# A change to a kernel

A Trainium2 kernel in raw Bass. Each change is traced through the code before it is run; then its result is given, and at the end why.

## The inputs

From the reference program:

~~~python
D_MODEL = 1024
BATCH = 1
SEQ = 512
DEPTH = 1
HEAD_DIM = 64
RWKV_HEADS = 16
RWKV_DIM = RWKV_HEADS * HEAD_DIM
DECAY_LORA = 64
AAA_LORA = 64
GATE_LORA = 160
GN_EPS = HEAD_DIM * 1e-5
RWKV_IN = 3 * RWKV_DIM + DECAY_LORA + AAA_LORA + GATE_LORA
DIL_GROUPS = ((128, 1), (512, 4), (2048, 16))
HEADS_PER_GROUP = 4
ATTN_HEADS = 3 * HEADS_PER_GROUP
ATTN_DIM = ATTN_HEADS * HEAD_DIM
ATTN_OUT_DIM = HEADS_PER_GROUP * HEAD_DIM
IN_SPLITS = (RWKV_DIM, RWKV_DIM, RWKV_DIM, DECAY_LORA, AAA_LORA, GATE_LORA,
             ATTN_DIM, ATTN_DIM, ATTN_DIM, D_MODEL, D_MODEL)
N_IN = RWKV_IN + 3 * ATTN_DIM + 2 * D_MODEL
MEM_LEN = 256
XATTN_HEADS = 4
XATTN_HEAD_DIM = D_MODEL // XATTN_HEADS
FFN_DIM = 4 * D_MODEL
NORM_EPS = 1e-6
DEPTH_2 = 2
F_WIDTH = D_MODEL
F_GROUP_DIM = 128
F_GROUPS = F_WIDTH // F_GROUP_DIM
RET_HEADS = 4
RET_DK = D_MODEL // RET_HEADS
RET_DV = D_MODEL // RET_HEADS
RET_QK = RET_HEADS * RET_DK
RET_V = RET_HEADS * RET_DV
CHUNK = 128
N_MOD = 6
def setup_inputs(seed=0):
    out = dict(first_inputs(seed))
    for name, value in second_inputs(seed + 1).items():
        if name != "x":
            out[name + "_2"] = value
    return out
def setup_inputs(seed=0):
    import zlib
    import numpy as np
    out = dict(_drawn_inputs(seed))
    spreads = {}
    factors = {'norm_mix_g': 3.945,
     'w2': 3.452,
     'a0': 4.133,
     'k_k': 5.35,
     'k_a': 3.173,
     'gn_w': 8.0,
     'gn_b': 8.0,
     'norm_x_g': 8.0,
     'norm_mem_g': 8.0,
     'norm_ffn_g': 3.089,
     'norm1_g_2': 7.319,
     'norm2_g_2': 6.045,
     'conv_b_2': 6.457,
     'final_g_2': 2.843}
    for name, (base, spread) in spreads.items():
        noise = np.random.default_rng([zlib.crc32(name.encode()), seed]).standard_normal(out[name].shape)
        drawn = base * np.exp(spread * noise) if base else spread * noise
        out[name] = __import__('jax').numpy.asarray(drawn.astype(out[name].dtype))
    for name, factor in factors.items():
        out[name] = (out[name] * factor).astype(out[name].dtype)
    return out
~~~

## The kernel

This version passes the check below. Parts that the changes do not touch are left out, as marked.

~~~python
import itertools
from contextlib import ExitStack
import numpy as np
import concourse.bass as bass
from concourse import mybir
P = 128
F32 = mybir.dt.float32
F32R = mybir.dt.float32r
ALU = mybir.AluOpType
ACT = mybir.ActivationFunctionType
AX_X = mybir.AxisListType.X
D = 1024
S = 512
M = 256
KT = D // P
TC = S // P
CH = 64
# ... lines 18 to 25 left out
AHEAD = 3
# ... lines 27 to 58 left out
        self.tiles, self.stages, self.source, self.conv, self.splits, self.gates = [], {}, [], [], {}, {}
# ... lines 60 to 114 left out
    def split(self, name, buf, n, free_after, but=0):
        self.splits[name] = (len(self.conv), len(self.conv) + n)
# ... lines 117 to 119 left out
        self.splits[name] = (len(self.conv), len(self.conv) + 2 * KT)
# ... lines 121 to 123 left out
def make_plan():
    p = Plan()
    p.split("n_mix", "A1", 8, None)
    for half in range(2):
        p.plain(f"qk{half}", "w_in_attn", 0, 768 * half, 6)
        p.token_major(f"v{half}", "w_in_attn", 0, 1536 + 384 * half, 384, TC)
# ... lines 130 to 156 left out
    before = "x_out"
# ... lines 158 to 161 left out
        before = f"down{c}"
    for l in range(LAYERS):
        p.split_halves(f"n1_{l}", "A1", "up3" if l == 0 else f"ff_in{l - 1}_2")
# ... lines 165 to 178 left out
        before = f"ret_out{l}"
# ... lines 180 to 186 left out
def build_program(nc, plan, ap, out):
    tiles, stages, conv, splits = plan.tiles, plan.stages, plan.conv, plan.splits
# ... lines 189 to 202 left out
    with ctx:
# ... lines 204 to 436 left out
            late = 1 if name == "Y" and p + 1 < PAIRS else 0
            eng.wait_ge(sem("rw_made"), STEP_NO[name, p] + 1 - early + late)
        def slot_of(name, p):
            return psum[:, 3:5, :] if STEP_NO[name, p] % 2 else psum[:, 5:7, :]
        def in_columns(name, p, w):
            return slot_of(name, p)[:, :, 0:4 * w].rearrange("p b (d s) -> p b d s", s=w)
        def by_token(x):
            return x.rearrange("p d h s -> p h d s")
        def by_head(x):
            return x.rearrange("p (d r) s -> p r d s", r=2)
        HALVES = slice(0, CH), slice(CH, P)
        def state(c):
            return SC_[:, c, :] if c > 1 else NP_[:, 0, :]
        def by_chunk(a):
            return a.rearrange("p (c t) -> p c t", t=CH)
        SIDE = [(n, 0) for n in ("zw", "za", "kb")]
        for p in range(PAIRS + 1):
            for n, q in (("bo", p), ("ty", p - 1), ("ks", p + 1), ("zg", p - 1), ("kb", p + 1)):
                if 0 <= q < PAIRS:
                    SIDE.append((n, q))
        SIDE_AT = {}
        for n, key in enumerate(SIDE):
            SIDE_AT[key] = n
        def side_free(eng, name, p):
            if SIDE_AT[name, p]:
                eng.wait_ge(sem("side_emptied"), SIDE_AT[name, p])
        def side_made(eng, name, p):
            eng.wait_ge(sem("side_made"), sum(1 for n, _ in SIDE[:SIDE_AT[name, p] + 1] if n != "kb"))
        def rsqrt(n):
            return stats[:, n % 2, :]
        def beside(p):
            if p + 2 < PAIRS:
                return list(range(*stages[f"rkv{p + 2}"]))
            t = stages["gate_a"][0] + 4 * (p + 2 - PAIRS)
            return list(range(t, t + 4))
        NORMS = ["mix", "mem", "x", "ffn", "final", "n2_0", "n1_1", "n2_1", "out"]
        CLOSED = {"final": f"down{len(chunks_of(FF1)) - 1}"}
        for l in range(LAYERS):
            CLOSED[f"n2_{l}"] = f"out{l}"
            CLOSED["out" if l == LAYERS - 1 else f"n1_{l + 1}"] = f"ff_out{l}_{len(chunks_of(FF2)) - 1}"
        FULL = KT - TAIL
        def squares_before(name):
            return sum(FULL + 2 * TAIL if n in CLOSED else KT for n in NORMS[:NORMS.index(name)])
        def half_square(name, j, h):
            return squares_before(name) + FULL + TAIL * h + j - FULL
        def half_tile(name, j):
            return TAIL * list(CLOSED).index(name) + j - FULL
        LATE_AT, STAT_AT, CAST_AT = (1, 3, 5), 7, (0, 2, KT - 1)
        def half_cols(h):
            return slice(W2 * h, W2 * (h + 1))
        def late_at(name):
            return (1, 3, 4) if name == "out" else LATE_AT
        def stat_at(name):
            return 6 if name == "out" else STAT_AT
        def split_source(q, cols):
            if conv[q][3] == slice(0, S):
                return tmp[:, q % 2, cols]
            return normalised_half(q)
        def normalised_half(q):
            return banks[5 + q % 2][:, 0:W2]
        def half_bank(h):
            return banks[7 if h else 4]
# ... lines 499 to 505 stand in the diff
        REQUESTS = [(None, TC)]
        REQUESTS += [(stages["rkv0"][1] - 1, 2 * TC, 3)]
        for p in range(PAIRS):
            last = stages[f"rkv{p + 1}"][1] - 1 if p + 1 < PAIRS else stages["gate_a"][0] + 3
            REQUESTS += [(last, 2 * TC)] * (p > 0) + [(last, 2 * TC, 3)] * (p + 1 < PAIRS)
        REQUESTS += [(stages["gate_a"][1] - 1, 2 * TC)]
        REQUESTS += [(stages["mix_out"][0] + 4, M // P), (stages["mem_k"][0] + 4, TC), (stages["up0"][0] + 2, TC, 2)]
        REQUESTS += half_requests("final")
        for l in range(LAYERS):
            if l:
                REQUESTS += half_requests(f"n1_{l}")
            for hd in range(XH):
                before = f"ret_k{l}_{hd + 1}" if hd + 1 < XH else f"ret_g{l}_{hd}"
                REQUESTS += [(stages[before][1] - 1, TC, AHEAD + (hd + 1 == XH))]
            REQUESTS += half_requests(f"n2_{l}")
        REQUESTS += half_requests("out")
        POOL_FROM = 5
        LAST_INVERSE = tmp[:, 0, half_cols(0)]
        X_PARTS = [(0, 1), (1, 2), (2, 4), (4, 6), (6, 8)]
        @block.sync
        def _(sp):
            first_up = min(u for u, _, _ in tiles[stages["up0"][0]]["blocks"])
            for u in range(n_units):
                n = u - first_up - 3 - ADA_LATE
                for i in (ada_units(n) if 0 <= n < ADA_SPAN else ()):
                    if i == 0:
                        sp.wait_ge(sem("x_done"), 1)
                    if i >= 4:
                        sp.wait_ge(sem("ada_used"), i - 3)
                    sp.dma_start(ADA_W[:, i % 4, :], ap["ada"][i]).then_inc(sem(f"ada_landed{i % 4}"), 16)
                if u == 2:
                    sp.wait_ge(sem(f"ld_x{len(X_PARTS) - 1}"), 16)
                if u == 3:
                    sp.dma_start(table[:, 256:TTOTAL], ap["table"][:, 256:TTOTAL]).then_inc(sem("ld_masks"), 16)
                    sp.dma_start(DIST, ap["dist"]).then_inc(sem("ld_dist"), 16)
                k = u % RAWS
                if u >= RAWS:
                    low_made(sp, u - RAWS)
                if u == 0:
                    sp.dma_start(params[:, 0:KT], ap["params"][:, 0:KT]).then_inc(sem("ld_gain"), 16)
                sp.dma_start(w_raw[:, k, :], ap["weights"][u]).then_inc(sem(f"w_landed{k}"), 16)
                for i in ((2,), (3, 4))[u] if u < 2 else ():
                    a, b = X_PARTS[i]
                    sp.dma_start(H[:, a:b, :], ap["x"][:, a:b, :]).then_inc(sem(f"ld_x{i}"), 16)
                if u == 2:
                    sp.dma_start(table[:, 0:256], ap["table"][:, 0:256]).then_inc(sem("ld_table"), 16)
                    sp.dma_start(params[:, KT:PTOTAL], ap["params"][:, KT:PTOTAL]).then_inc(sem("ld_params"), 16)
            pieces = [(0, 0, 4), (0, 4, 8), (1, 0, 2), (1, 2, 4), (1, 4, POOL_FROM)]
            for h, j0, j1 in pieces:
                sp.wait_ge(sem("y_done"), KT * h + j1)
                sp.dma_start(out[:, j0:j1, half_cols(h)], H[:, j0:j1, half_cols(h)]).then_inc(sem("stored"), 16)
            sp.wait_ge(sem("stored"), 16 * len(pieces))
            sp.wait_ge(sem("stored_last"), 16 * 2)
        @block.gpsimd
        def _(pool):
            done = [0]
            def low_weights(end):
                for u in range(done[0], min(end, n_units)):
                    if u in BY_VECTOR:
                        continue
                    k = u % RING
                    pool.wait_ge(sem("w_high" if u else "first_high"), u + 1)
# ... lines 568 to 583 left out
            for r, (t, cols, *ahead) in enumerate(REQUESTS):
                ahead = ahead[0] if ahead else AHEAD
                low_weights(max(u for u, _, _ in tiles[t]["blocks"]) + 1 + ahead if t is not None else AHEAD)
# ... lines 587 to 597 left out
        def _(pe):
            seen = {"low": 0, "weights": 0}
            def tile(t, first_conv, n=S, only=None, half=None, norm=None, scaled=True, inside=None):
                T = tiles[t]
                if T["previous"] is not None and not only and half != 1:
                    evacuated(pe, T["previous"])
                if norm and half == 1 and not only:
                    pe.wait_ge(sem("half_taken"), half_tile(norm, t - stages[CLOSED[norm]][0]) + 1)
                cols = slice(0, n) if half is None else half_cols(half)
                late = KT if conv[first_conv][3] == half_cols(0) and half != 0 else 0
                src = acts[T["src"]] if scaled else acts["A2"]
                dst = banks[bank_of(t)]
                for i, (u, col, k) in enumerate(T["blocks"]):
                    if only is not None and i != only:
# ... lines 612 to 614 left out
                    elif u + 1 > seen["weights"]:
# ... lines 616 to 620 left out
                    elif made > seen["low"]:
# ... lines 622 to 642 left out
                    if last_block[u] == (t, i) and not last and half != 0:
                        mm.then_inc(sem("unit_used"), 1)
                if last and half != 0:
                    mm.then_inc(sem("tile_done"), 1)
                elif last and norm:
# ... lines 648 to 666 left out
                pe.wait_ge(sem("sq_used"), s)
                pe.wait_ge(sem("stats_ready"), requests[0])
                chunks, o = range(TC // 2 * h, TC // 2 * (h + 1)), half_bank(h)
                for c in chunks:
                    nc.tensor.matmul(o[:, c:c + 1], square_sum[:, c * P:(c + 1) * P], ones[:, 0:1],
                                     start=(c == chunks[0]), stop=False, skip_group_check=True)
                pe.wait_ge(sem("sq_ready"), s + 1)
                for c in chunks:
                    mm = nc.tensor.matmul(o[:, c:c + 1], squares[:, s % 2, c * P:(c + 1) * P], ones[:, 0:1],
                                          start=False, stop=True, skip_group_check=True)
                mm.then_inc(sem("sq_used"), 1)
            def sum_first_half(name):
                pe.wait_ge(sem("sq_used"), half_square(name, KT - 1, 0) + 1)
                pe.wait_ge(sem("stats_ready"), requests[0])
                for c in range(TC // 2):
                    mm = nc.tensor.matmul(half_bank(0)[:, c:c + 1], square_sum[:, c * P:(c + 1) * P], ones[:, 0:1],
                                          start=(c == 0), stop=True, skip_group_check=True)
                if name == "final":
                    pe.wait_ge(sem("scaled_sq_used"), FULL + TAIL)
                    for c in range(TC // 2):
                        mm = nc.tensor.matmul(half_bank(0)[:, TC + c:TC + c + 1], scaled_square_sum[:, c * P:(c + 1) * P],
                                              ones[:, 0:1], start=(c == 0), stop=True, skip_group_check=True)
                mm.then_inc(sem("first_half_summed"), 1)
            def sum_second_half(norm):
                sum_half(norm, 1)
                if norm == "final":
                    s = FULL + 2 * TAIL - 1
                    chunks = range(TC // 2, TC)
                    pe.wait_ge(sem("scaled_sq_used"), s)
                    for c in chunks:
                        nc.tensor.matmul(half_bank(1)[:, TC + c:TC + c + 1], scaled_square_sum[:, c * P:(c + 1) * P],
                                         ones[:, 0:1], start=(c == chunks[0]), stop=False, skip_group_check=True)
                    pe.wait_ge(sem("scaled_sq_ready"), s + 1)
                    for c in chunks:
                        mm = nc.tensor.matmul(half_bank(1)[:, TC + c:TC + c + 1], scaled_squares[:, s % 2, c * P:(c + 1) * P],
                                              ones[:, 0:1], start=False, stop=True, skip_group_check=True)
                    mm.then_inc(sem("scaled_sq_used"), 1)
            def spread_half(norm, h):
                if norm == "final":
                    pe.wait_ge(sem("both_inverses"), h + 1)
                spread(half_bank(h), W2, first=TC // 2 if norm == "final" else 0)
            def closing(name, split, norm, first=0, behind=lambda t: None):
                t0, t1 = stages[name]
                for t in range(t0 + first, t1 - TAIL):
                    tile(t, splits[split][0])
                    behind(t)
                for t in range(t1 - TAIL, t1):
                    tile(t, splits[split][0], half=0, norm=norm)
                tile(t1 - 4, splits[split][0], half=1, norm=norm)
                sum_first_half(norm)
                n = len(tiles[t1 - 3]["blocks"])
                for i in range(n):
                    if i == n - 2:
                        spread_half(norm, 0)
                    tile(t1 - 3, splits[split][0], only=i, half=1, norm=norm)
                for t in (t1 - 2, t1 - 1):
                    tile(t, splits[split][0], half=1, norm=norm)
            def opening_halves(name, split, norm):
                t0 = stages[name][0]
                for h in range(2):
                    for k in range(KT):
                        for t in range(t0, t0 + 3):
# ... lines 729 to 736 stand in the diff
                    for t in range(t0, t0 + 3):
                        tile(t, splits[split][0], only=k)
                    if k == 4:
                        pe.wait_ge(sem("sq_used"), squares_before("ffn") + KT)
                        pe.wait_ge(sem("stats_ready"), requests[0])
                        for c in range(TC):
                            mm = nc.tensor.matmul(banks[5][:, c:c + 1], square_sum[:, c * P:(c + 1) * P], ones[:, 0:1],
                                                  start=(c == 0), stop=True, skip_group_check=True)
                        mm.then_inc(sem("ffn_summed"), 1)
                    if k == 6:
                        spread(banks[4])
            def spread_residual():
                r = requests[0] - 2
                for c in range(TC):
                    mm = nc.tensor.transpose(banks[6][:, c * P:(c + 1) * P],
                                             rsqrt(r + c // 2)[:, c % 2:c % 2 + 1].to_broadcast([P, P]), ident)
                mm.then_inc(sem("residual_spread"), 1)
            def spread(bank, n=S, first=0):
                requests[0] += 1
                r = requests[0] - 1
                pe.wait_ge(sem("inverse_ready"), r + 1)
                for c in range(n // P):
                    mm = nc.tensor.transpose(bank[:, c * P:(c + 1) * P],
                                             rsqrt(r)[:, first + c:first + c + 1].to_broadcast([P, P]), ident)
                mm.then_inc(sem("spread"), 1)
            def together(ts, split):
                for k in range(len(tiles[ts[0]]["blocks"]) if ts else 0):
                    for t in ts:
                        tile(t, splits[split][0], only=k)
            def opening(name, split, count):
                together(range(stages[name][0], stages[name][0] + count), split)
            def stage(name, split, n=S, norm=None, opened=0):
                opening(name, split, opened)
                for t in range(stages[name][0] + opened, stages[name][1]):
                    tile(t, splits[split][0], n)
                if norm:
                    sum_last(norm)
                    spread(banks[4])
            def gate_tile(name, split, j, blocks=range(KT)):
                for k in blocks:
                    tile(plan.gates[name][0][j], splits[split][0], only=k)
            def gated_stage(name, one, other, done=0):
                for t in range(stages[name][0] + done, stages[name][1]):
                    tile(t, splits[one if t in plan.gates[name][0] else other][0])
            pe.wait_ge(sem("warm_ready"), 1)
            for _ in range(3):
                nc.tensor.matmul(banks[7][:], tmp[:, 0, 0:P], tmp[:, 0, :], start=True, stop=True)
            q0, n_mix = stages["qk0"][0], splits["n_mix"][0]
            def unscaled(t, blocks):
                for k in blocks:
                    tile(t, n_mix, only=k, scaled=False)
            unscaled(q0, range(0, 4))
            unscaled(q0 + 1, range(0, 2))
            unscaled(q0, range(4, 6))
            unscaled(q0 + 1, range(2, 4))
            unscaled(q0, range(6, 7))
            unscaled(q0 + 1, range(4, 6))
            unscaled(q0, range(7, KT))
            unscaled(q0 + 1, range(6, KT))
            unscaled(q0 + 2, range(0, 5))
            pe.wait_ge(sem("ld_table"), 16)
            sum_last("mix")
# ... lines 799 to 803 left out
            for ts, blocks in (((v0, v0 + 1), range(2)), ((v0 + 2, v0 + 3), range(2)), (range(*stages["v0"]), range(2, KT))):
                for k in blocks:
                    for t in ts:
                        tile(t, n_mix, only=k)
            def slot(it, part):
                for n in slot_pieces(it, part):
                    tile((NOW[0] + NOW[1])[n // KT], splits["n_mix"][0], only=n % KT)
# ... lines 811 to 852 left out
            def next_blocks(i, blocks):
                for k in blocks:
                    tile(stages["rkv1"][0] + i, splits["n_mix"][0], only=k)
# ... lines 856 to 944 left out
            def side(name, p):
# ... lines 946 to 952 left out
                elif name == "za":
                    mm = nc.tensor.matmul(b[:], LW_DA[64:128, :], LORA[64:128, :], start=True, stop=True)
                elif name == "zg":
# ... lines 956 to 960 left out
                elif name == "ks":
                    mm = key_sums(b, p)
                elif name == "kb":
# ... lines 964 to 970 left out
                elif name == "bo":
# ... lines 972 to 994 left out
            def pieces_until(end, inside=None):
                while piece[0] < min(end, KT * len(filler)):
                    tile(filler[piece[0] // KT], n_mix, only=piece[0] % KT, inside=inside)
# ... lines 998 to 1146 left out
            for i, t in enumerate(range(*stages["mix_out"])):
                for k in range(KT):
                    if i == 4 and k == 4:
                        sum_last("mem", M)
                    tile(t, splits["merged"][0], only=k)
# ... lines 1152 to 1164 left out
            def x_out_blocks(j, blocks):
                for k in blocks:
                    tile(x_out + j, splits["x_o"][0], only=k)
            def x_query_blocks(j, blocks):
                for k in blocks:
                    tile(stages["x_q"][0] + j, splits["n_x"][0], only=k)
            opening("x_q", "n_x", 2)
            x_query_blocks(2, range(3))
            for hd in range(XH):
# ... lines 1174 to 1188 left out
                elif hd + 1 < XH:
# ... lines 1190 to 1222 left out
            for c, _ in enumerate(chunks_of(FF1)):
                for name, split in ((f"up{c}", "n_ffn"), (f"down{c}", f"hidden{c}")):
                    t0, t1 = stages[name]
                    def conditioning(t):
                        i = t - stages["up0"][0] - 2 - ADA_LATE
                        for u in (ada_units(i) if 0 <= i < ADA_SPAN else ()):
                            if u % ADA_CHUNKS == ADA_CHUNKS - 1:
                                modulation(u // ADA_CHUNKS)
                    opened = 0
                    if name == "up0":
                        opened = 3
                        opening_unscaled(name, split)
                    elif name == f"down{c}":
                        opened = 2
                        opening(name, split, 2)
                    for t in range(t0, t0 + opened):
                        conditioning(t)
                    if name == CLOSED["final"]:
                        closing(name, split, "final", opened, conditioning)
                    else:
                        for t in range(t0 + opened, t1):
                            tile(t, splits[split][0])
                            conditioning(t)
            for l in range(LAYERS):
                t0 = stages[f"fourier_in{l}"][0]
                def fourier_group(j):
                    g = KT * l + j
                    if j == 0:
                        pe.wait_ge(sem("fourier_tables"), 16 * (l + 1))
                    pe.wait_ge(sem("f_folded"), g + 1)
                    if g >= 2:
                        pe.wait_ge(sem("f_features"), g - 1)
                    for c in range(TC):
                        mm = nc.tensor.matmul(banks[4 + j % 2][:, c * P:(c + 1) * P],
                                              FOLDED[:, j % 2, c * P:(c + 1) * P], CS_FEAT, start=True, stop=True)
                    mm.then_inc(sem("f_feat"), 1)
                def cosines(o, features):
                    for r in range(2):
                        nc.tensor.matmul(o[:, 2 * r:HALF_WAVES:4], features(2 * r), QUARTER_COS[r], start=True, stop=True)
                    for c in range(2):
                        mm = nc.tensor.matmul(o[:, 1:HALF_WAVES:2], features(4 + 2 * c), ODD_COS[c], start=(c == 0),
                                              stop=(c == 1))
                    return mm
                def fourier_tokens(p):
                    n = KT // 2 * l + p
                    pe.wait_ge(sem("f_features"), 2 * n + 2)
                    if n == 0:
                        pe.wait_ge(sem("residual_copied"), 1)
                    if n >= 2:
                        pe.wait_ge(sem("f_unfolded"), n - 1)
                    b = banks[6 + p % 2]
                    cosines(b, lambda i: PF[:, i, p, :])
                    o = b[:, HALF_WAVES - 1:512]
                    for r in range(2):
                        nc.tensor.matmul(o[:, 4 - 2 * r:256:4], PF[:, 2 * r + 1, p, :], QUARTER_SIN[r], start=True, stop=True)
                    for c in range(2):
                        mm = nc.tensor.matmul(o[:, 1:256:2], PF[:, 5 + 2 * c, p, :], ODD_SIN[c], start=(c == 0),
                                              stop=(c == 1))
                    mm.then_inc(sem("f_made"), 1)
                def fourier_nyquist():
                    pe.wait_ge(sem("f_features"), KT * (l + 1))
                    columns = PF.rearrange("p i q (g f) -> p i (q g) f", f=CH)
                    cosines(banks[4][0:KT, :], lambda i: columns[:, i + 1, :, 0]).then_inc(sem("f_nyquist"), 1)
                opening_halves(f"fourier_in{l}", f"n1_{l}", f"n1_{l}" if l else "final")
# ... lines 1287 to 1300 stand in the diff
                fourier_group(KT - 2)
                gate_tile(f"fourier_out{l}", f"n1_{l}", 0, range(KT // 2 + 1))
                fourier_tokens(2)
                fourier_group(KT - 1)
                gate_tile(f"fourier_out{l}", f"n1_{l}", 0, range(KT // 2 + 1, KT))
                fourier_tokens(3)
                fourier_nyquist()
                gate_tile(f"fourier_out{l}", f"n1_{l}", 1)
                gated_stage(f"fourier_out{l}", f"n1_{l}", f"fourier{l}", 2)
                def head_tiles(hd, what):
                    for t in range(*stages[f"ret_{what}{l}_{hd}"]):
                        tile(t, splits[f"n1_{l}"][0])
                head_tiles(0, "q")
                head_tiles(0, "k")
                head_tiles(0, "v")
                for hd in range(XH):
                    n = XH * l + hd
                    head_tiles(hd, "g")
                    pe.wait_ge(sem("ret_low"), 5 * n + 2 + hd % 2)
                    for c in range(TC):
                        if TC * n + c >= 2:
                            pe.wait_ge(sem("ret_masked"), TC * n + c - 1)
                        for k in range(2):
                            o, cols = banks[4 + c % 2][:], slice(c * P, (c + 1) * P)
                            nc.tensor.matmul(o, RK_HI[:, k, cols], RQ_HI[:, k, :], start=(k == 0), stop=False)
                            nc.tensor.matmul(o, RK_HI[:, k, cols], RQ_LO[:, k, :], start=False, stop=False)
                            mm = nc.tensor.matmul(o, RK_LO[:, k, cols], RQ_HI[:, k, :], start=False, stop=(k == 1))
                        mm.then_inc(sem("ret_raw"), 1)
                    if hd + 1 < XH:
                        head_tiles(hd + 1, "q")
                    else:
                        gate_tile(f"ret_out{l}", f"n1_{l}", 0)
                    pe.wait_ge(sem("ret_low"), 5 * n + 5)
                    if hd:
                        pe.wait_ge(sem("tmp_ready"), splits[f"ret{l}"][0] + 2 * hd)
                    for d in range(2):
                        for c in range(TC):
                            o, cols, high = banks[6 + d][:], slice(P * d, P * (d + 1)), RP_HI[:, c // 2, c % 2, :]
                            nc.tensor.matmul(o, RV_HI[:, c, cols], high, start=(c == 0), stop=False)
                            nc.tensor.matmul(o, RV_HI[:, c, cols], RP_LO[:, c, :], start=False, stop=False)
                            mm = nc.tensor.matmul(o, RV_LO[:, c, cols], high, start=False, stop=(c == TC - 1))
                        mm.then_inc(sem("ret_y"), 1)
                    if hd + 1 < XH:
                        tile(stages[f"ret_k{l}_{hd + 1}"][0], splits[f"n1_{l}"][0])
                    else:
                        gate_tile(f"ret_out{l}", f"n1_{l}", 1, range(0, KT // 2))
                    pe.wait_ge(sem("ret_sq_sum"), n + 1)
                    for c in range(TC):
                        mm = nc.tensor.matmul(banks[5][:, c:c + 1], ROT[:, 2, c * P:(c + 1) * P], ones[:, 0:1], start=True,
                                              stop=True)
                    mm.then_inc(sem("ret_var"), 1)
                    if hd + 1 < XH:
                        tile(stages[f"ret_k{l}_{hd + 1}"][0] + 1, splits[f"n1_{l}"][0])
                    else:
                        gate_tile(f"ret_out{l}", f"n1_{l}", 1, range(KT // 2, KT))
                    pe.wait_ge(sem("ret_copied"), 2 * n + 2)
                    spread(banks[6])
                    if hd + 1 < XH and hd % 2:
                        head_tiles(hd + 1, "v")
                gated_stage(f"ret_out{l}", f"n1_{l}", f"ret{l}", 2)
                closing(f"out{l}", f"m{l}", f"n2_{l}")
                opening_halves(f"ff_in{l}_0", f"n2_{l}", f"n2_{l}")
                for c, _ in enumerate(chunks_of(FF2)):
# ... lines 1364 to 1369 left out
                    else:
                        closing(f"ff_out{l}_{c}", f"ff{l}_{c}", "out" if l == LAYERS - 1 else f"n1_{l + 1}", 2)
            sum_second_half("out")
            spread_half("out", 1)
# ... lines 1374 to 1378 left out
        def _(act):
            ahead = [0]
# ... lines 1381 to 1393 left out
            def cast_to(last):
                while ahead[0] <= last:
                    u, k = ahead[0], ahead[0] % RING
# ... lines 1397 to 1400 left out
                    ahead[0] += 1
# ... lines 1402 to 1422 left out
            def take_together(ts, take, ahead):
                us = sorted({u for t in ts for u, _, _ in tiles[t]["blocks"]})
                cast_to(us[-1] + ahead)
# ... lines 1426 to 1443 left out
            def square_half(name, j, h):
# ... lines 1445 to 1452 left out
                if name == "final":
                    scaled_square(j, s - squares_before(name), half_cols(h))
            def closing(name, following=None):
                t0 = stages[CLOSED[name]][0]
                for j in range(FULL):
# ... lines 1458 to 1460 left out
                    if name == "final":
                        scaled_square(j, j, slice(0, S))
                follow(t0 + FULL)
                for j in range(FULL, KT):
                    square_half(name, j, 0)
                    cast_to(tiles[t0 + KT - 1]["blocks"][-1][0])
                    if following:
                        cast_opening(following, spare_slots(name))
# ... lines 1469 to 1471 left out
            def high_halves(split, norm, following, shifts=None):
                for i, q in enumerate(range(*splits[split])):
                    for j in range(FULL + 1, KT):
                        if i == LATE_AT[j - FULL - 1]:
                            square_half(norm, j, 1)
# ... lines 1477 to 1486 left out
            for j in range(KT):
# ... lines 1488 to 1491 left out
                if j == 1:
                    act.wait_ge(sem("w_landed0"), 16)
                    nc.scalar.copy(w_hi[:, 0, UNIT // 2:UNIT], w_raw[:, 0, UNIT // 2:UNIT]).then_inc(sem("w_high"), 1)
                    ahead[0] = 1
# ... lines 1496 to 1507 left out
            def take_operand(t):
                half = int(t >= stages["qk1"][0])
                j, T = t - stages[f"qk{half}"][0], tiles[t]
                if T["rows"]:
                    take_tile(t, VT[:, T["token"], 384 * half:384 * half + 384], 384)
                else:
                    take_tile(t, QK[:, 6 * half + j, :], scale=0.125 if j < 3 else 1.0)
# ... lines 1515 to 1793 left out
            for c, _ in enumerate(chunks_of(FF1)):
# ... lines 1795 to 1804 left out
                if CLOSED["final"] == f"down{c}":
                    closing("final", "fourier_in0")
# ... lines 1807 to 1809 left out
            for l in range(LAYERS):
                act.dma_start(DFT, ap["dft"]).then_inc(sem("fourier_tables"), 16)
                high_halves(f"n1_{l}", f"n1_{l}" if l else "final", f"fourier_in{l}", shifts_of(l, 0))
# ... lines 1813 to 1928 left out
                for c, (a, n) in enumerate(chunks_of(FF2)):
                    t0 = stages[f"ff_in{l}_{c}"][0]
                    q = splits[f"ff{l}_{c}"][0]
                    for j in range(n):
                        i = FF2 * l + a + j
                        for half in range(2):
                            if 2 * i + half >= 2:
                                act.wait_ge(sem("conv_done"), 2 * i + half - 1)
                            take_tile(t0 + 2 * j + half, FRAW[:, half, 8:8 + S])
# ... lines 1938 to 1946 left out
                    elif l < LAYERS - 1:
                        closing(f"n1_{l + 1}", f"fourier_in{l + 1}")
# ... lines 1949 to 1963 left out
        def _(dve):
# ... lines 1965 to 2024 left out
            def add_half_squares(name, j, h):
# ... lines 2026 to 2029 left out
                if name == "final":
# ... lines 2031 to 2044 left out
                do(V_.tensor_scalar(two, two, EPS, None, ALU.add), "stats_ready")
            def half_statistic(name, h):
                if h:
                    dve.wait_ge(sem("sq_used"), half_square(name, KT - 1, h) + 1)
                else:
                    dve.wait_ge(sem("first_half_summed"), list(CLOSED).index(name) + 1)
                if name == "final":
                    final_statistic(h)
                    return
                statistic(half_bank(h)[:, TC // 2 * h:TC // 2 * (h + 1)], D, TC // 2, EPS)
            def spread_of(name):
                if name == "final":
                    r = counts["stats_ready"] - 1
                    dve.wait_ge(sem("inverse_ready"), r + 1)
                    one, two = rsqrt(r)[:, 0:TC // 2], rsqrt(r)[:, TC // 2:TC]
                    do(V_.tensor_tensor(two, two, one, ALU.mult), "both_inverses")
                spread_out()
            def add_half(name, j, h, scale):
                t = stages[CLOSED[name]][0] + j
                x, y = H[:, j, half_cols(h)], banks[bank_of(t)][:, half_cols(h)]
                if h:
                    tile_done(dve, t)
                else:
                    dve.wait_ge(sem("half_done"), half_tile(name, j) + 1)
                ins = (V_.tensor_tensor(x, x, y, ALU.add) if scale is None else
                       V_.scalar_tensor_tensor(x, y, scale, x, ALU.mult, ALU.add))
                do(ins, *((f"bank_free{bank_of(t)}", tiles[t]["use"]) if h else ("half_taken", half_tile(name, j) + 1)))
            def closing(name, scale, behind=lambda j: None):
                t0 = stages[CLOSED[name]][0]
                for j in range(FULL + 1):
                    if j:
                        add_squares(name, j - 1)
                        if name == "final":
                            add_scaled(j - 1, slice(0, S))
                    if j < FULL:
                        add_to_h(t0 + j, j, scale(j))
                    else:
                        add_half(name, FULL, 0, scale(FULL))
                    behind(j)
                for j in range(FULL + 1, KT):
                    add_half(name, j, 0, scale(j))
                    add_half_squares(name, j - 1, 0)
                    behind(j)
                add_half_squares(name, KT - 1, 0)
                half_statistic(name, 0)
                add_half(name, FULL, 1, scale(FULL))
                spread_of(name)
            def last_half(name, i, scale):
                for j in range(FULL + 1, KT):
                    if i == late_at(name)[j - FULL - 1]:
                        add_half_squares(name, j - 1, 1)
                        add_half(name, j, 1, scale(j))
                if i == stat_at(name):
                    half_statistic(name, 1)
                if i == KT:
                    spread_of(name)
            def half_inverse(h):
                return half_bank(h)[:, 0:W2]
            def split_halves(split, name, scale, gain, shifts=None):
                q0, q1 = splits[split]
                at = [0]
                def lows(end):
                    for i in range(at[0], end):
# ... lines 2108 to 2113 stand in the diff
                    h, j = divmod(i, KT)
                    do(V_.scalar_tensor_tensor(normalised_half(q0 + i), H[:, j, half_cols(h)], gain(j),
                                               half_inverse(h), ALU.mult, ALU.mult), "tmp_ready")
                    lows(i)
                lows(2 * KT)
            def inverse_deviation(name, n=S, beside=lambda: None):
                dve.wait_ge(sem("sq_used"), squares_before(name) + KT)
                statistic(banks[5][:, 0:n // P], D, n // P, EPS)
                beside()
                spread_out()
            def scaled_by(dst, src, g, signal, n=S):
                do(V_.scalar_tensor_tensor(dst, src, g, banks[4][:, 0:n], ALU.mult, ALU.mult), signal)
            def add_to_h(t, j, scale=None):
                if scale is None:
                    take_tile(t, lambda b: V_.tensor_tensor(H[:, j, :], H[:, j, :], b[:], ALU.add))
                else:
                    take_tile(t, lambda b: V_.scalar_tensor_tensor(H[:, j, :], b[:], scale, H[:, j, :], ALU.mult,
                                                                   ALU.add))
            do(V_.memset(tmp[:, 0, :], 0.0), "warm_ready")
            dve.wait_ge(sem("w_landed0"), 16)
            do(V_.tensor_copy(w_hi[:, 0, 0:UNIT // 2], w_raw[:, 0, 0:UNIT // 2]), "first_high")
            dve.wait_ge(sem("ld_gain"), 16)
            for j in range(KT):
                dve.wait_ge(sem("x_high"), j + 1)
                do(V_.scalar_tensor_tensor(acts["A2"][:, 1, j, :], H[:, j, :], prm("g_mix", j),
                                           acts["A2"][:, 0, j, :].bitcast(F32), ALU.mult, ALU.subtract), "x_low")
            for j in range(KT - 1):
                add_squares("mix", j)
            inverse_deviation("mix")
            def normalised(j, d):
                scaled_by(d, H[:, j, :], prm("g_mix", j), "tmp_ready")
                if j == 1:
                    do(V_.tensor_copy(square_sum[:], banks[4][:]))
                if j in (1, 2, 3, 5):
                    query_or_key(0.125 if j < 4 else 1.0)
            taken = [0]
            def query_or_key(scale):
                i = taken[0]
                taken[0] += 1
                take_tile(stages["qk0"][0] + i, lambda b: V_.scalar_tensor_tensor(
                    QK[:, i, :], b[:], scale, square_sum[:], ALU.mult, ALU.mult))
            split_all("n_mix", normalised)
            query_or_key(1.0)
            query_or_key(1.0)
            dve.wait_ge(sem("ld_params"), 16)
            do(V_.memset(RAW, 0.0))
            do(V_.tensor_scalar(half_k_a, prm("k_a", 0, KT), 0.5, None, ALU.mult))
            do(V_.tensor_scalar(rest_k_a, half_k_a, -1.0, 1.0, ALU.mult, ALU.add))
            do(V_.tensor_scalar(half_bias, prm("w0", 0, 16), 0.5, None, ALU.mult), "rw_zeroed")
            do(V_.memset(MCX, 0.0))
            def difference(t, i):
                evacuated(dve, t)
                raw = RAW[:, i % 2, :]
                do(V_.tensor_tensor(DIFF, raw[:, 7:7 + S], raw[:, 8:8 + S], ALU.subtract))
            def mixed(i, mu, dst):
                do(V_.scalar_tensor_tensor(dst, DIFF, prm("mu", mu), RAW[:, i % 2, 8:8 + S], ALU.mult, ALU.add), "shift_done")
            def shift(t, i, mu, dst):
                difference(t, i)
                mixed(i, mu, dst)
            def pair_difference(p, i):
                difference(stages[f"rkv{p}"][0] + i, 3 + 3 * p + i)
            def pair_mixed(p, i):
                mixed(3 + 3 * p + i, 8 * i + p, (R, K, V)[i])
# ... lines 2177 to 2180 left out
            def shift_slot(it):
                for t in slot_tiles(it, 0) + slot_tiles(it, 1) + slot_tiles(it, 2):
# ... lines 2183 to 2185 left out
                    elif i >= 3:
# ... lines 2187 to 2518 left out
            def beside_norm(j):
# ... lines 2520 to 2522 left out
                elif j == 5:
# ... lines 2524 to 2593 left out
            for c, _ in enumerate(chunks_of(FF1)):
# ... lines 2595 to 2601 left out
                def behind(j):
                    modulate(16 * c + 8 + j)
                    l = 16 * c + 8 + j - (ADA_SPAN + ADA_LATE + 2)
                    if 0 <= l < LAYERS:
# ... lines 2606 to 2608 left out
                        for i in range(2):
                            do(V_.scalar_tensor_tensor(scaled[:, 16 * l + 8 * i:16 * l + 8 * i + 8],
                                                       mods[:, ADA * l + 24 * i + 8:ADA * l + 24 * i + 16], 1.0,
                                                       prm(f"norm{i + 1}_{l}", 0, 8), ALU.add, ALU.mult))
                    if l == LAYERS:
                        do(V_.tensor_tensor(both_gains, scaled[:, 0:KT], prm("g_final", 0, KT), ALU.mult))
                if CLOSED["final"] == f"down{c}":
                    closing("final", lambda j: None, behind)
# ... lines 2617 to 2620 left out
            for l in range(LAYERS):
# ... lines 2622 to 2625 left out
                if l:
                    split_halves(f"n1_{l}", f"n1_{l}", lambda j: mods[:, ADA * (l - 1) + 40 + j:ADA * (l - 1) + 41 + j],
                                 gain(0), shifts_of(l, 0))
                else:
                    split_halves("n1_0", "final", lambda j: None, lambda j: both_gains[:, j:j + 1], shifts_of(0, 0))
# ... lines 2631 to 2734 left out
                for c, (a, n_hidden) in enumerate(chunks_of(FF2)):
                    t0 = stages[f"ff_in{l}_{c}"][0]
                    def gated(j, d):
                        i = FF2 * l + a + j
                        for half in range(2):
                            evacuated(dve, t0 + 2 * j + half)
                            raw, o, col = FRAW[:, half, :], CONV[:, i % 2, half, :], FF2 * half + a + j
# ... lines 2742 to 2749 left out
                    if c == len(chunks_of(FF2)) - 1:
                        closing("out" if l == LAYERS - 1 else f"n1_{l + 1}", lambda j: mod(5, j))
# ... lines 2752 to 2761 left out
def constant_arrays():
# ... lines 2763 to 2794 left out
    quarter, half = np.arange(CH), np.arange(P)
    dft = [sequence_waves(i, 4 * np.arange(CH + 1))[0], sequence_waves(i, 4 * quarter[1:])[1]]
    dft += sequence_waves(i, 4 * quarter + 2)
    for c in range(2):
        dft += sequence_waves(i + P * c, 2 * half + 1)
# ... lines 2800 to 2817 left out
def lay_out(inputs, plan):
# ... lines 2819 to 2825 left out
    group = [np.arange(P) + P * (2 * g + half) for half in range(2) for g in range(3)]
# ... lines 2827 to 2834 left out
    for u, src in enumerate(plan.source):
# ... lines 2836 to 2841 left out
        elif src[0] == "rows":
# ... lines 2843 to 2882 left out
~~~

## The check

Each version is built for the chip and then run in the instruction-level simulator with its race detector on. The run must end, and the outputs must be finite and agree with the reference within bounds. A version can fail by a data race, a semaphore race, a deadlock, NaN or inf, wrong values, a read of memory that it has not written, or a refusal by the build. The simulator fills memory that was never written with NaN and refuses most reads of bytes that still belong to an earlier tile.

## Change 1, to the kernel above

~~~diff
--- before.py
+++ after.py
@@ -499,7 +499,7 @@
         def half_requests(name):
             t = stages[CLOSED[name]][1] - 1
             n = TC if name == "final" else TC // 2
-            return [(t, n, spare_slots(name)), (t, n, 3)] if name != "out" else [(t, n, 0)] * 2
+            return [(t, n, spare_slots(name)), (t, n, 4 if name == "final" else 3)] if name != "out" else [(t, n, 0)] * 2
         def spare_slots(name):
             t0, t1 = stages[CLOSED[name]][0] + FULL, stages[CLOSED[name]][1] - 1
             return RING - 1 - tiles[t1]["blocks"][-1][0] + tiles[t0]["blocks"][0][0]
@@ -729,8 +729,13 @@
                             tile(t, splits[split][0], only=k, half=h)
                         if h == 0 and k == 3:
                             sum_second_half(norm)
-                        if h == 0 and k == (5 if norm == "final" else 4):
+                        if h == 0 and k == 4 and norm != "final":
                             spread_half(norm, 1)
+                    if norm == "final":
+                        for k in range(KT):
+                            if h == 0 and k == 2:
+                                spread_half(norm, 1)
+                            tile(t0 + 3, splits[split][0], only=k, half=h)
             def opening_unscaled(name, split):
                 t0 = stages[name][0]
                 for k in range(KT):
@@ -1287,14 +1292,15 @@
                 if l == 0:
                     spread_residual()
                 for j in range(2, KT):
-                    if j == 2:
-                        for k in range(KT // 2):
-                            tile(t0 + 3, splits[f"n1_{l}"][0], only=k)
-                    elif j == 3:
-                        for k in range(KT // 2, KT):
-                            tile(t0 + 3, splits[f"n1_{l}"][0], only=k)
+                    ahead = 1 if l == 0 else 0
+                    if j in (2, 3):
+                        for k in range(KT // 2 * (j - 2), KT // 2 * (j - 1)):
+                            tile(t0 + 3 + ahead, splits[f"n1_{l}"][0], only=k)
+                    elif ahead and j >= KT - 2:
+                        for k in range(KT // 2 * (j - KT + 2), KT // 2 * (j - KT + 3)):
+                            tile(t0 + KT - 1, splits[f"n1_{l}"][0], only=k)
                     else:
-                        tile(t0 + j, splits[f"n1_{l}"][0])
+                        tile(t0 + j + ahead, splits[f"n1_{l}"][0])
                     fourier_group(j - 2)
                     if j >= 4 and j % 2 == 0:
                         fourier_tokens((j - 4) // 2)
@@ -2108,6 +2114,8 @@
                         low(q0 + i, None if shifts is None else shifts[:, i % KT:i % KT + 1])
                     at[0] = max(at[0], end)
                 for i in range(2 * KT):
+                    if name == "final" and i == KT:
+                        lows(KT)
                     last_half(name, i, scale)
                     if i in LATE_AT:
                         lows(i)
~~~

### Trace

1. Hunks in order.
 - `half_requests`: the second "final" request has ahead 4 instead of 3 (GpSimd, weight lows).
 - `opening_halves`: for "final", `spread_half(norm, 1)` leaves k == 5. Tile t0+3 is now computed per half, after the loop over t0..t0+2, with the spread before its k == 2. This touches t0+3's bank, bank 7, `both_inverses`, `spread` and `tile_done`.
 - Fourier loop: at l == 0 the tile indices move one ahead, and t0+7 is split over j = 6, 7.
 - `split_halves` (VectorE): for "final", `lows(KT)` runs before `last_half` at i == 8.

2. Constants. `LATE_AT = (1, 3, 5)` is indexed by `j - FULL - 1` for j up to 7, so TAIL = 4 and FULL = 4. `RING` and the body of `cast_opening` are left out. Requests for heads already use `AHEAD + (hd + 1 == XH)`, which reaches 4.

3. Tile coverage at l == 0. Opening: t0..t0+2, then t0+3, both halves. Loop: j=2 gives t0+4 blocks 0..3; j=3 gives t0+4 blocks 4..7; j=4 gives t0+5; j=5 gives t0+6; j=6 gives t0+7 blocks 0..3 (4*(6-6)..4*(6-5)); j=7 gives t0+7 blocks 4..7. All eight tiles appear once, in order. At l == 1, ahead = 0: j=2, 3 give t0+3, then t0+j for 4..7. This is the old sequence.

4. Does t0+3 overwrite a live bank? `if T["previous"] is not None and not only and half != 1: evacuated(...)` fires for only = 0, half = 0, since `not 0` is true. If the banks rotate over four, the previous tile is the last down tile, j = 7. VectorE frees it in `add_half(name, 7, 1, ...)`, called in `last_half` at i == 5. That precedes i == 8, so the wait can be met without the second spread. The h = 1 half skips the wait, but h = 0 already waited for the whole bank.

5. Accumulation and counting. h = 0 of t0+3 finishes its eight blocks before h = 1 begins, so no two groups are open in one bank. `tile_done` is incremented only for half != 0: t0, t0+1, t0+2 at k = 7 of h = 1, then t0+3. The order is ascending, as the count needs. Neither `tile_done` nor `unit_used` is raised in half 0, so t0+3's weight stays resident for its second half.

6. Could the moved spread deadlock VectorE against TensorE? TensorE now runs k = 0..7 of t0..t0+2 before the spread, and so needs the low of q0+7. In the old loop, `lows(i)` after iteration 7 covers only q0..q0+6. At i == 8 `spread_of` then calls `spread_out()`, which depends on TensorE's spread. Without the new line this would be a cycle. With `if name == "final" and i == KT: lows(KT)`, low q0+7 is issued first. Its source was produced at i == 7, and ScalarE's high for q0+7 needs only that `tmp_ready`.

7. The rest of that chain. At i == 7, `half_statistic(name, 1)` waits for `sq_used`, raised by `sum_second_half` at k == 3, h == 0. That needs lows 0..3 and the square of j = 7, which follows `add_half` at i = 5. `both_inverses` reaches 2 at i == 8, after low 7. TensorE then goes through t0+3 k = 0, 1 and meets `pe.wait_ge(sem("both_inverses"), h + 1)`. No cycle appears among these two.

8. Weights of t0+3. Is its unit cast and made low before the second spread? Taking one unit per tile (consistent with `AHEAD = 3` and three opened tiles), with U the last down unit, t0+3 is U+4. The pool runs `low_weights(U + 1 + 4)`, so it makes U+4 before serving the inverse; with 3 it would have stopped at U+3, though TensorE asks for U+4 before the spread. GpSimd then waits for `w_high` to reach U+5. ScalarE must cast U+4 before it blocks on the source of i = 8. `CAST_AT = (0, 2, KT - 1)` gives three casting points before i = 8, on top of `spare_slots` = RING - 1 - 3. With RING at least 5 for an ahead of 4, that is at least one spare unit plus three, if each point casts one more, reaching U+4 by i = 7. The body (lines 1477 to 1486) is left out, so this stays a residual risk.

9. Ring slots. U-3..U are released when closing's second halves end, before the opening. Four held units t0..t0+3 fit a ring of five, with one slot for t0+4.

10. `lows(KT)` and later trips. `at[0]` becomes 8. At i = 8 the closing `lows(8)` has an empty range, and i = 9 makes low 8. Nothing is done twice. Bank 5 + (q0+7) % 2 is next written at i = 9, after low 7 on the same engine. The low follows the ScalarE high of the same operand; `low` itself is left out but receives the same arguments. At i = 8 the new normalised half goes to the other of banks 5 and 6.

11. Spread into bank 7. `spread(half_bank(1), W2, first=TC // 2)` overwrites the sums that the statistic read. `inverse_ready` follows `stats_ready`, which follows that read. t0+3 uses neither bank 4 nor 7. The order of requests on TensorE is unchanged, so `requests[0] - 2` in `spread_residual` still names the first of the two.

12. Fourier order. `fourier_group(0)` now follows t0+4 blocks 0..3, whose bank needs t0 evacuated; folding t0 needs no group. At j=4, t0+5 needs t0+1. At j=5, t0+6 needs t0+2, whose `FOLDED` slot waits at most for group 0, issued at j=2. At j=6, t0+7 needs t0+3, whose slot needs group 1, issued at j=3. The gate tile after group 6 needs t0+4, whose slot needs group 2, issued at j=4. Every dependency is issued earlier.

13. Does moving t0+4 ahead of group 0 need a cast that ScalarE makes only after group 0's features? Casting three ahead, the take of t0+1 brings t0+4, and that take needs no group. The taking lines are left out, so a little risk stays.

14. Arithmetic is unchanged: the same blocks accumulate in each output, and `late` selects the second-half conversions for half 1 in `tile`.

15. Weighing. The riskiest new access is t0+3's half 0 before the second spread, where a lost low or cast would hang the run. The low is closed by `lows(KT)` and the weight low by ahead 4; the cast rests on `CAST_AT` and unseen lines. No race or wrong index was found. The forecast is a pass, with deadlock as the main alternative.

Verdict before the run: it passes the check (chance of passing: 80 in 100).

### Result

The version passed the check. It also gave the right result on a Trainium2 chip.

## Why change 1 passed

A near version deadlocked:

~~~text
DeadlockException: Deadlock detected!
simulate(): machine quiescent with 24 timeline(s) still parked — deadlock:
  Core 0: PE waits for DVE, DVE waits for PE.
  Core 0: PE is stuck at I-13594 (Matmult, kernel.py:638): low_done (Sem140) is 97 and must be >= 98. DVE I-2
~~~

From that version to this one:

~~~diff
--- before.py
+++ after.py
@@ -2115,4 +2115,6 @@
                     at[0] = max(at[0], end)
                 for i in range(2 * KT):
+                    if name == "final" and i == KT:
+                        lows(KT)
                     last_half(name, i, scale)
                     if i in LATE_AT:
~~~

The risky place is the second "final" spread. TensorE now runs k = 0..7 of the first three tiles, then blocks 0 and 1 of `t0 + 3`, before `spread_half(norm, 1)`. Block k = 7 needs the low of operand q0+7. In `split_halves`, the `lows(i)` that ends trip i makes lows only up to i-1, so after i = 7 the last one is q0+6. Trip i = 8 first enters `last_half`, where `spread_of(name)` runs `spread_out()`, which consumes TensorE's spread. The added `if name == "final" and i == KT:` with `lows(KT)` issues low q0+7 before that.

The near version lacks exactly those two lines. Its message says "PE waits for DVE, DVE waits for PE", with PE at a Matmult because `low_done` "is 97 and must be >= 98": one low short. The missing low is likely that of q0+7. The VectorE side of the message is cut off, so its wait, likely inside `spread_out()`, is read from the code. The rule comes from the code: each queue issues in its own order, so the low must stand ahead of the VectorE wait whose producer on TensorE needs it. For the other norms the spread stays at k == 4, and lows 0..4 suffice.

The trace in hindsight. The forecast was right. Step 6 decided it: it found the cycle between TensorE's k = 7 block and `spread_out()`, and named `lows(KT)` as the line that opens it. The near version's deadlock, one low short, agrees. Step 4's bank rotation, step 8's one unit per tile, `RING` of at least 5 and casts at each `CAST_AT` point, step 9's ring of five, step 10's body of `low` and step 13's casting order rested on left-out lines or a guess. The pass settles that these do not deadlock the run, though it does not confirm each assumed value. The chip's right result is separate evidence for the version. Whether ahead 3 would have hung at the second "final" request is not run.

To carry over. When a TensorE spread is moved behind more matmul blocks, find the last operand low those blocks wait for, and check that VectorE issues that low before its own wait on the spread; a loop that makes lows one trip late leaves the last one out.
